# A change to a kernel

A Trainium2 kernel in raw Bass. Each change is traced through the code before it is run; then its result is given, and at the end why.

## The inputs

From the reference program:

~~~python
D_MODEL = 1024
BATCH = 1
SEQ = 1024
DEPTH = 2
CHUNK = 64
SSD_HEADS = 16
SSD_HEAD_DIM = 64
SSD_INNER = SSD_HEADS * SSD_HEAD_DIM
SSD_GROUPS = 2
SSD_STATE = 128
SSD_CONV = 4
SSD_CHUNK = CHUNK
SSD_CONV_DIM = SSD_INNER + 2 * SSD_GROUPS * SSD_STATE
SGU_BLOCK = 128
SGU_GROUPS = 8
SGU_WIDTH = 1024
SGU_GROUP_DIM = SGU_WIDTH // SGU_GROUPS
EVEN_IN = SSD_INNER + SSD_CONV_DIM + SSD_HEADS + 2 * SGU_WIDTH
EVEN_MIX = SSD_INNER + SGU_WIDTH
DIFF_HEADS = 8
DIFF_HEAD_DIM = 64
DIFF_V_DIM = 2 * DIFF_HEAD_DIM
DIFF_QK = DIFF_HEADS * 2 * DIFF_HEAD_DIM
Q_BLOCK = 128
D_FF = 4 * D_MODEL
DEEPNORM_ALPHA = (2 * DEPTH) ** 0.25
DEEPNORM_BETA = (8 * DEPTH) ** -0.25
N_EVEN = (DEPTH + 1) // 2
N_ODD = DEPTH // 2
LN_EPS = 1e-5
kernel_name = 'hybrid_ssd_sgu_diffattn_deepnorm'
~~~

The reference program's inputs, by name, type and shape:

~~~text
x: float32 [1, 1024, 1024]
even_w_in: float32 [1, 1024, 4624]
even_conv_w: float32 [1, 4, 1536]
even_conv_b: float32 [1, 1536]
even_dt_bias: float32 [1, 16]
even_a_log: float32 [1, 16]
even_d: float32 [1, 16]
even_ssd_norm_w: float32 [1, 1024]
even_sgu_ln_g: float32 [1, 1024]
even_sgu_ln_b: float32 [1, 1024]
even_sgu_w: float32 [1, 8, 128, 128]
even_sgu_b: float32 [1, 8, 128]
even_w_out: float32 [1, 2048, 1024]
odd_w_qkv: float32 [1, 1024, 3072]
odd_lambda_q1: float32 [1, 64]
odd_lambda_k1: float32 [1, 64]
odd_lambda_q2: float32 [1, 64]
odd_lambda_k2: float32 [1, 64]
odd_subln_w: float32 [1, 128]
odd_w_out: float32 [1, 1024, 1024]
ln_mix_g: float32 [2, 1024]
ln_mix_b: float32 [2, 1024]
ln_ffn_g: float32 [2, 1024]
ln_ffn_b: float32 [2, 1024]
mlp_w_up: float32 [2, 1024, 4096]
mlp_w_down: float32 [2, 4096, 1024]
~~~

## The kernel

This version passes the check below. Parts that the changes do not touch are left out, as marked.

~~~python
import math
from contextlib import ExitStack, contextmanager
import concourse.bass as bass
from concourse import mybir
F32 = mybir.dt.float32
F32R = mybir.dt.float32r
ALU = mybir.AluOpType
ACT = mybir.ActivationFunctionType
P = 128
D = 1024
SEQ = 1024
KT = D // P
TT = SEQ // P
HALF = 512
F_FF = 4 * D
HEADS = 16
HPT = 2
GROUPS = 2
TPG = KT // GROUPS
CONV = 4
CHUNK = 64
QK = D
SGU_G = 8
DIFF_H = 8
ALPHA = 4.0 ** 0.25
EPS = 1e-5
LAMBDA_INIT = 0.8 - 0.6 * math.exp(-0.3)
SCALE = 64 ** -0.5
NEG = -1e30
SHARED = 46400 // 4 + TT * D
COL_Z, COL_X = 0, D
COL_B = 2 * D
COL_C = COL_B + GROUPS * P
COL_DT = COL_C + GROUPS * P
COL_U = COL_DT + HEADS
COL_V = COL_U + D
N_DT, N_SSD = 0, 1
SSD_TILES = 2 + 2 * TPG
N_SGU = N_SSD + GROUPS * SSD_TILES
N_MLP0 = N_SGU + SGU_G
N_ATT = N_MLP0 + F_FF // P
N_MLP1 = N_ATT + 3 * DIFF_H
N_END = N_MLP1 + F_FF // P
Q_SSD = 0
Q_V = Q_SSD + KT
Q_SGU = Q_V + KT
Q_MLP0 = Q_SGU + SGU_G
Q_ATT = Q_MLP0 + F_FF // P
Q_MLP1 = Q_ATT + DIFF_H
Q_END = Q_MLP1 + F_FF // P
D_SSD = 0
D_SGU = D_SSD + KT // 2
D_MLP0 = D_SGU + SGU_G // 2
D_MLP1 = D_MLP0 + F_FF // P // 2
D_END = D_MLP1 + F_FF // P // 2
H_SGU = KT
H_MLP0 = H_SGU + SGU_G
H_MLP1 = H_MLP0 + F_FF // P
ROW_CW, ROW_CB, ROW_NW, ROW_SUB = 0, CONV * 12, CONV * 12 + 12, CONV * 12 + 20
ROWS = ROW_SUB + 1
SMALL = 11
DA, ACS, DT, DECAY, CHUNKDECAY = range(5)
ORDER = [7, 0, 6, 1, 5, 2, 4, 3]
BLOCKS = TT + 1
GROUP = ((0, 1, 6, 7), (2, 3, 4, 5))
UP_AT = {0: (0, 0), 1: (0, 1), 2: (1, 0), 3: (1, 1), 5: (2, 0), 7: (2, 1)}
UNITS = [(s, b) for gr in GROUP for s in gr for b in range(2)]
UNITS_AT = {0: (0, 0), 1: (0, 3), 2: (3, 6), 3: (6, 8), 4: (8, 10), 5: (10, 12), 6: (12, 14), 7: (14, 16)}
class Chain:
    def __init__(self, eng, sem):
        self.eng, self.sem, self.k, self.off = eng, sem, 0, 0
    def __call__(self, ins):
        ins.then_inc(self.sem, 1)
        self.k += 1
        self.eng.wait_ge(self.sem, self.off + self.k)
    @contextmanager
    def loop(self, times, steps):
        with self.eng.Fori(0, times) as i:
            off, k = self.off, self.k
            if steps:
                self.off = self.off + i * steps
            yield i
            assert self.k - k == steps, (self.k - k, steps)
            self.off, self.k = off, k + steps * times
class Index:
    def __init__(self, at, off=0, half=0):
        self.at, self.off, self.half = at, off, half
    def __add__(self, k):
        return Index(self.at + k, self.off, self.half)
    def count(self, k, per=1):
        return self.off * per + (self.at * per + k)
    @property
    def slot(self):
        return self.at % 2
    def filled(self):
        return self.half * 16 + 16 * (self.at // 2 + 1)
def build(nc, t, out):
    with ExitStack() as ctx:
        program(nc, ctx, t, out)
def program(nc, ctx, t, out):
    def sb(name, shape, dt=F32, at=None):
        return (at or ctx).enter_context(nc.sbuf_tensor(name, shape, dt))
    def sem(name):
        return ctx.enter_context(nc.semaphore(name))
    act_hi = sb("act_hi", [P, KT, SEQ], F32R)
    act_lo = sb("act_lo", [P, KT, SEQ], F32R)
    at = ExitStack()
# ... lines 108 to 116 left out
    wd_hi = sb("wd_hi", [P, 2, D], F32R)
# ... lines 118 to 129 left out
    ostat = sb("ostat", [P, 3, TT])
    def share(*tensors, at=None):
        at = at or ctx
        return [sb(name, shape, dt, at) for name, shape, dt in tensors]
    at = ExitStack()
# ... lines 135 to 144 left out
        at=tmp_at)
# ... lines 146 to 161 left out
    q_hi, q_lo, k_hi, k_lo, v_hi, v_lo, pt_hi, pt_lo = share(
        *[(f"{x}_{y}", [P, SEQ], F32R) for x in "qk" for y in ("hi", "lo")],
        *[(f"{x}_{y}", [P, TT, P], F32R) for x in ("v", "pt") for y in ("hi", "lo")], at=at)
# ... lines 165 to 172 left out
    up_ps = [ctx.enter_context(nc.psum_tensor(f"up_ps{i}", [P, SEQ], F32)) for i in range(2)]
    dn_ps = [ctx.enter_context(nc.psum_tensor(f"dn_ps{i}", [P, SEQ], F32)) for i in range(2)]
# ... lines 175 to 181 left out
    wd_in = [sem("wd_in0"), sem("wd_in1")]
    wd_rounded = sem("wd_rounded")
    wd_split = sem("wd_split")
# ... lines 185 to 249 left out
    vt_done = sem("vt_done")
    vt_rounded = sem("vt_rounded")
    v_ready = sem("v_ready")
    s_done = sem("s_done")
    ptb_done = sem("ptb_done")
    ptb_rounded = sem("ptb_rounded")
    ptb_ready = sem("ptb_ready")
    o_read = sem("o_read")
    du_done = sem("du_done")
    du_free = sem("du_free")
# ... lines 260 to 262 left out
    attn_ready = sem("attn_ready")
    pt_done = sem("pt_done")
    pt_rounded = sem("pt_rounded")
    pt_ready = sem("pt_ready")
# ... lines 267 to 269 left out
    os_dve = sem("os_dve")
# ... lines 271 to 277 left out
    def halves(x):
        return x.rearrange("p (b n) -> p b n", b=2)
    def eight(ps):
        return ps[:, :].rearrange("p (k n) -> p k n", k=KT)
    def mlp_load(eng, load, l, n0):
        with eng.Fori(0, F_FF // P // 2) as i:
            for u in range(2):
                load(Index(n0 + u, i * 2, i), t["mlp_w_up"][l], (i * 2 + u) * P)
    def mlp_strips(eng, strip, l, q0):
        with eng.Fori(0, F_FF // P // 2) as i:
            for u in range(2):
                strip(Index(q0 + u, i * 2, i), t["mlp_w_down"][l], i * 2 * P + u * P)
    def ln_load(eng, number, gname, bname, l):
        eng.wait_ge(ln_done, TT * number)
        eng.dma_start(gam[:, :], t[gname][l].partition_broadcast(P)).then_inc(ln_in, 16)
        eng.dma_start(bet[:, :], t[bname][l].partition_broadcast(P)).then_inc(ln_in, 16)
    def ln_order(number):
        return [s for gr in GROUP for s in gr] if number == 3 else list(range(TT))
    def wait_piece(eng, p):
        if p % 4 == 3:
            eng.wait_ge(v_done, TT * (p // 4 + 1))
        else:
            eng.wait_ge(v_piece, p // 4 * 3 + p % 4 + 1)
    def ebuf(s):
        w = (s + 1) * P
        return slice(0, w) if s >= 4 else slice(BLOCKS * P - w, BLOCKS * P)
    def four(ps):
        return ps.rearrange("p (k n) -> p k n", k=4)
    def hid_group(hid, gr):
        pairs = hid[:, 0, :].rearrange("p (a n) -> p a n", n=2 * P)
        return pairs[:, 0:4:3, :] if gr == 0 else pairs[:, 1:3, :]
    def group_ps(ps, gr):
        return ps.rearrange("p (a n) -> p a n", n=2 * P)
# ... lines 311 to 313 left out
        def load(n, w, col):
            if n.at >= 2:
                sp_.wait_ge(wu_split, n.count(-1))
            sp_.dma_start(wu_raw[:, n.slot], w.rearrange("(k p) n -> p k n", p=P)[:, :, bass.ds(col, P)]
                          ).then_inc(wu_in[n.slot], 16)
# ... lines 319 to 342 left out
    def _(pool):
        def strip(q, w, row):
            if q.at >= 2:
                pool.wait_ge(wd_split, q.count(-1))
            pool.dma_start(wd_raw[:, q.slot], w[bass.ds(row, P), :]).then_inc(wd_in[q.slot], 16)
        small = [
# ... lines 349 to 386 left out
        for b in range(2):
            for kp in range(KT // 2):
                q = Q_V + b * (KT // 2) + kp
                pool.wait_ge(wd_split, q - 1)
                pool.dma_start(halves(wd_raw[:, q % 2]),
                               w_in[2 * kp * P:2 * (kp + 1) * P, COL_V + b * HALF:COL_V + (b + 1) * HALF]
# ... lines 393 to 408 left out
        def att_strip(q, row):
            pool.wait_ge(wd_split, q.count(0))
            pool.dma_start(wd_raw[:, 0], w_out1[bass.ds(row, P), :]).then_inc(wd_in[q.slot], 16)
        with pool.Fori(0, DIFF_H // 2) as i:
            for u in range(2):
                att_strip(Index(Q_ATT + u, i * 2, i), i * 2 * P + u * P)
        pool.wait_ge(du_done, 2 * TT * DIFF_H)
        pool.wait_ge(wd_split, Q_MLP1)
        ln_load(pool, 3, "ln_mix_g", "ln_mix_b", 1)
        mlp_strips(pool, strip, 1, Q_MLP1)
        ln_load(pool, 4, "ln_ffn_g", "ln_ffn_b", 1)
    @block.tensor
    def _(pe):
        mm = nc.tensor.matmul
        def three(ps, hi, lo, mhi, mlo, start, stop):
            mm(ps, hi, mhi, start=start, stop=False)
            mm(ps, hi, mlo, start=False, stop=False)
            return mm(ps, lo, mhi, start=False, stop=stop)
        def up(n):
            pe.wait_ge(wu_split, n.count(1))
            for b in range(2):
                if n.at >= 2:
                    pe.wait_ge(up_free, n.count(b - 3, 2))
                for k in range(KT):
                    cut = slice(b * HALF, (b + 1) * HALF)
                    last = three(up_ps[n.slot][:, cut], wu_hi[:, n.slot, k, :], wu_lo[:, n.slot, k, :],
                                 act_hi[:, k, cut], act_lo[:, k, cut], k == 0, k == KT - 1)
                last.then_inc(up_done, 1)
        def down(d, width, q, h):
            pe.wait_ge(wd_split, q.count(width))
            for s in range(TT):
                if 8 * d.at + s >= 2:
# ... lines 441 to 483 left out
        def feature_tile(g, j, more):
            J = Index(g * TPG, j)
            xn = Index(N_SSD + g * SSD_TILES + 2, j * 2, j)
            def running_sums(head, ps):
                for c in range(TT):
                    last = mm(ps[:, c * P:(c + 1) * P], parj[:, c, DA, head:head + 1].broadcast_to([P, P]),
                              upper[:, :], start=True, stop=True, skip_group_check=True)
                last.then_inc(cum_done, 1)
# ... lines 492 to 555 left out
        for b in range(2):
            for kp in range(KT // 2):
                q = Q_V + b * (KT // 2) + kp
                pe.wait_ge(wd_split, q + 1)
                for kk in range(2):
                    k = 2 * kp + kk
# ... lines 562 to 595 left out
        def mlp(n0, q0, d0, h0):
            with pe.Fori(0, F_FF // P // 2) as i:
                for u in range(2):
                    up(Index(n0 + u, i * 2, i))
                down(Index(d0, i), 2, Index(q0, i * 2, i), Index(h0, i * 2))
# ... lines 601 to 603 left out
        pt_ps, o_ps = up_ps[0][:, 0:HALF], up_ps[0][:, HALF:SEQ]
        fill_ps, unit_ps = up_ps[1][:, 0:HALF], up_ps[1][:, HALF:SEQ]
        def up_half(n, b):
            if b == 0:
                pe.wait_ge(wu_split, n.count(1))
            pe.wait_ge(up_free, n.count(b, 2))
            for k in range(KT):
                last = three(fill_ps, wu_hi[:, n.slot, k, :], wu_lo[:, n.slot, k, :],
                             act_hi[:, k, b * HALF:(b + 1) * HALF], act_lo[:, k, b * HALF:(b + 1) * HALF],
                             k == 0, k == KT - 1)
            last.then_inc(up_done, 1)
        def scores(parity, k):
            s = ORDER[k]
            width = (s + 1) * P
            (qh, ql), (kh, kl) = qs[parity], ks[parity]
            for m in range(2):
                d = slice(m * 64, (m + 1) * 64)
                for at in range(0, width, HALF):
                    cut = slice(at, min(at + HALF, width))
                    last = three(dn_ps[m][:, cut], qh[d, s * P:(s + 1) * P], ql[d, s * P:(s + 1) * P],
                                 kh[d, cut], kl[d, cut], True, True)
            last.then_inc(s_done, 1)
        def units(H, at, to):
            for x in range(at, to):
                s, b = UNITS[x]
                pe.wait_ge(du_free, H.count(x, 2 * TT)) if H.at or x else None
                for st, mv in ((hid_hi, wd_hi), (hid_hi, wd_lo), (hid_lo, wd_hi)):
                    last = mm(unit_ps, st[:, 0, s * P:(s + 1) * P], mv[:, 0, b * HALF:(b + 1) * HALF],
                              start=(mv is wd_hi and st is hid_hi), stop=(st is hid_lo))
                last.then_inc(du_done, 1)
        def sums_of_squares(H, gr):
            pe.wait_ge(osq_done, H.count(gr + 1, 2))
            for c in range(4):
                last = mm(unit_ps[:, c:c + 1], osq[:, c * P:(c + 1) * P], ones[:, 0:1], start=True, stop=True,
                          skip_group_check=True)
            last.then_inc(osum_done, 1)
        def head(H, parity, n, down, more):
            prev = H + -1
            for k in range(TT):
                s = ORDER[k]
                K = k
                if k < TT - 1 or more:
                    pe.wait_ge(s_biased, H.count(K + 1, TT))
                    if k == TT - 1:
                        pe.wait_ge(up_free, n.count(4, 2))
                        scores(1 - parity, 0)
                    else:
                        scores(parity, k + 1)
                if k == 0:
                    pe.wait_ge(up_free, n.count(0, 2))
                    if down:
                        pe.wait_ge(du_free, prev.count(0, 2 * TT)) if prev.at else None
                    for c in range(TT):
                        last = nc.tensor.transpose(up_ps[1][:, c * P:(c + 1) * P], vT[:, c * P:(c + 1) * P],
                                                   ident[:, :])
                    last.then_inc(vt_done, 1)
                pe.wait_ge(attn_ready, H.count(K + 1, TT))
                e = e01[:, 0, ebuf(s)]
                for c in range(min(s + 1, 4)):
                    last = nc.tensor.transpose(pt_ps[:, c * P:(c + 1) * P], e[:, c * P:(c + 1) * P], ident[:, :])
                last.then_inc(pt_done, 1)
                if k == 0:
                    pe.wait_ge(v_ready, H.count(1))
                    if down:
                        sums_of_squares(prev, 1)
                at, to = UNITS_AT[k] if down else (0, 0)
                if k == 1 and down:
                    pe.wait_ge(os_dve, prev.count(2, 2))
                    pe.wait_ge(o_read, prev.count(2, 2))
                    pe.wait_ge(wd_split, Index(Q_ATT - 1, H.off).count(H.at))
                if k == 4:
                    if down:
                        pe.wait_ge(du_free, prev.count(8, 2 * TT))
                    sums_of_squares(H, 0)
                    if down:
                        pe.wait_ge(os_dve, H.count(1, 2))
                units(prev, at, min(at + 1, to))
                if more and k in UP_AT:
                    c, b = UP_AT[k]
                    up_half(n + c, b)
                if s >= 4:
                    pe.wait_ge(pt_ready, H.count(K + 1, TT))
                    for c in range(4, s + 1):
                        last = nc.tensor.transpose(pt_ps[:, (c - 4) * P:(c - 3) * P], e[:, c * P:(c + 1) * P],
                                                   ident[:, :])
                    last.then_inc(ptb_done, 1)
                units(prev, at + 1, min(at + 2, to))
                if s < 4:
                    pe.wait_ge(pt_ready, H.count(K + 1, TT))
                if k == 4:
                    pe.wait_ge(o_read, H.count(1, 2))
                if k == 0 and down:
                    pe.wait_ge(o_read, prev.count(2, 2))
                col = GROUP[k // 4].index(s) * P
                for c in range(s + 1):
                    if c == 4:
                        pe.wait_ge(ptb_ready, H.count(k // 2 + 1, 4))
                    last = three(o_ps[:, col:col + P], v_hi[:, c, :], v_lo[:, c, :], pt_hi[:, c, :], pt_lo[:, c, :],
                                 c == 0, c == s)
                if k % 4 == 3:
                    last.then_inc(o_done, 1)
                units(prev, at + 2, to)
        for c in range(3):
            for b in range(2):
                up_half(Index(N_ATT + c), b)
        pe.wait_ge(up_free, 2 * N_ATT + 4)
        scores(0, 0)
        head(Index(0), 0, Index(N_ATT + 3), False, True)
        with pe.Fori(0, DIFF_H // 2 - 1) as i:
            for u in range(2):
                head(Index(1 + u, i * 2), 1 - u, Index(N_ATT + 6 + 3 * u, i * 6, i * 3), True, True)
        head(Index(DIFF_H - 1), 1, Index(N_MLP1), True, False)
        last_head = Index(DIFF_H - 1)
        pe.wait_ge(du_free, last_head.count(0, 2 * TT))
        sums_of_squares(last_head, 1)
        pe.wait_ge(os_dve, last_head.count(2, 2))
        pe.wait_ge(wd_split, Q_MLP1)
        units(last_head, 0, 2 * TT)
        transposes(acc, 3)
        mlp(N_MLP1, Q_MLP1, D_MLP1, H_MLP1)
    @block.scalar
    def _(act):
        fn = nc.scalar.activation
        def round_up_weights(n):
            act.wait_ge(wu_in[n.slot], n.filled())
            if n.at >= 2:
                act.wait_ge(up_done, n.count(-2, 2))
            fn(wu_hi[:, n.slot], wu_raw[:, n.slot], ACT.Copy).then_inc(wu_rounded, 1)
        def round_strip(q):
            act.wait_ge(wd_in[q.slot], q.filled())
            fn(wd_hi[:, q.slot], wd_raw[:, q.slot], ACT.Copy).then_inc(wd_rounded, 1)
        def round_act(number, x):
            act.wait_ge(tr_done, TT * number + x + 1)
            s = ln_order(number)[x]
            fn(act_hi[:, :, s * P:(s + 1) * P], eight(up_ps[x % 2]), ACT.Copy).then_inc(tr_rounded, 1)
        def deviation(number, x):
            act.wait_ge(ln_var, TT * number + x + 1)
            m = moments[:, ln_order(number)[x], 2:3]
            fn(m, m, ACT.Sqrt).then_inc(ln_std, 1)
# ... lines 743 to 748 left out
        fn(feat[:, :], dn_ps[0][:, 0:ROWS], ACT.Copy)
        fn(skip[:, :], dn_ps[0][:, HALF:HALF + KT], ACT.Copy).then_inc(feat_done, 1)
        round_up_weights(Index(N_DT + 1))
        for b in range(2):
# ... lines 753 to 765 left out
        def conv_in(n, conv):
            for b in range(2):
                act.wait_ge(up_done, n.count(b + 1, 2))
                if b == 0 and conv.at >= 1:
                    act.wait_ge(conv_done, conv.count(0))
                fn(cin[:, CONV - 1 + b * HALF:CONV - 1 + (b + 1) * HALF], up_ps[n.slot][:, b * HALF:(b + 1) * HALF],
                   ACT.Copy).then_inc(up_free, 1)
        def silu_conv(conv, x):
            act.wait_ge(conv_done, conv.count(1))
            fn(x, x, ACT.Silu).then_inc(silu_done, 1)
        act.wait_ge(par_ready, 2)
        for g in range(GROUPS):
# ... lines 778 to 786 left out
            act.wait_ge(bt_done, g + 1)
            fn(b_tok[:, :, :], eight(dn_ps[0]), ACT.Copy).then_inc(bt_evac, 1)
            def feature_tile(j, more):
                J = Index(g * TPG, j)
# ... lines 791 to 795 left out
                for b in range(2):
                    act.wait_ge(up_done, (xn + 1).count(b + 1, 2))
                    fn(big[:, bass.ds(j + g * TPG, 1), b * HALF:(b + 1) * HALF],
                       up_ps[0][:, b * HALF:(b + 1) * HALF].unsqueeze(1), ACT.Silu).then_inc(up_free, 1)
                for head in range(HPT):
                    act.wait_ge(cum_done, J.count(head + 1, HPT))
# ... lines 802 to 819 left out
        for m in range(KT // 2):
# ... lines 821 to 828 left out
            if m == 0:
                act.wait_ge(acc_in, 16)
                for s in range(TT):
                    fn(acc[:, s, :], acc[:, s, :], ACT.Copy, scale=ALPHA).then_inc(acc_ready, 1)
        def v_out(b):
            for s in range(TT):
                act.wait_ge(v_done, b * TT + s + 1)
                ps = (up_ps, dn_ps)[s // 4][s % 4 // 2][:, (s % 2) * HALF:(s % 2 + 1) * HALF]
                fn(big[:, s, b * HALF:(b + 1) * HALF], ps, ACT.Gelu).then_inc(v_evac, 1)
# ... lines 838 to 848 left out
        with act.Fori(0, SGU_G // 2) as i:
            for u in range(2):
# ... lines 851 to 860 left out
                act.wait_ge(uy_ready, Index(u, i * 2).count(1))
                fn(hid_hi[:, u, :], u_t[:, :], ACT.Copy).then_inc(hid_rounded, 1)
        def mlp(n0, q0, d0, h0, l):
            def turn(i, last):
                for u in range(2):
# ... lines 866 to 873 left out
                    for b in range(2):
                        cut = slice(b * HALF, (b + 1) * HALF)
                        act.wait_ge(up_done, n.count(b + 1, 2))
                        fn(relu_h[:, b, :], up_ps[n.slot][:, cut], ACT.Relu).then_inc(up_free, 1)
                        act.wait_ge(up_free, n.count(b + 1, 2))
                        fn(hid_hi[:, u, cut], relu_h[:, b, :], ACT.Square).then_inc(sq_rounded, 1)
            turns = F_FF // P // 2
            with act.Fori(0, turns - l) as i:
                turn(i, False)
            if l:
                turn(turns - 1, True)
        def norm(number):
            for x in range(TT):
                deviation(number, x)
            if number < 4:
                for x, s in enumerate(ln_order(number)):
                    round_act(number, x)
                    fn(acc[:, s, :], acc[:, s, :], ACT.Copy, scale=ALPHA).then_inc(acc_ready, 1)
        norm(1)
        mlp(N_MLP0, Q_MLP0, D_MLP0, H_MLP0, 0)
        norm(2)
        pt_ps, o_ps = up_ps[0][:, 0:HALF], up_ps[0][:, HALF:SEQ]
        fill_ps = up_ps[1][:, 0:HALF]
        def half_out(n, c, b, parity):
            if c < 2:
                act.wait_ge(up_done, (n + c).count(b + 1, 2))
                fn((qs, ks)[c][parity][0][:, b * HALF:(b + 1) * HALF], fill_ps, ACT.Copy).then_inc(qkv_rounded, 1)
        def weights(H, k, parity):
            act.wait_ge(negmax, H.count(k + 1, TT))
            for m in range(2):
                e = e01[:, m, ebuf(ORDER[k])]
                last = fn(e, e, ACT.Exp, bias=cols[:, 2 + m:3 + m], scale=SCALE, accum_out=cols[:, 4 + m:5 + m])
            last.then_inc(e_done, 1)
        def group_out(H, gr):
            act.wait_ge(o_done, H.count(gr + 1, 2))
            fn(osq, o_ps, ACT.Square).then_inc(osq_done, 1)
            fn(hid_group(hid_hi, gr), group_ps(o_ps, gr), ACT.Copy, scale=feat[:, ROW_SUB:ROW_SUB + 1]
               ).then_inc(hid_rounded_att, 1)
        def deviations(H):
            act.wait_ge(os_ready, H.count(1))
            fn(ostat[:, 1, :], ostat[:, 1, :], ACT.Sqrt).then_inc(os_std, 1)
        def head(H, parity, n, down, more, filled):
            prev = H + -1
            for k in range(TT):
                if k and more and k - 1 in UP_AT:
                    half_out(n, *UP_AT[k - 1], 1 - parity)
                if k == 0:
                    act.wait_ge(vt_done, H.count(1))
                    fn(v_hi[:, :, :], eight(up_ps[1]), ACT.Copy).then_inc(vt_rounded, 1)
                    if down:
                        group_out(prev, 1)
                if k == 4:
                    group_out(H, 0)
                act.wait_ge(pt_done, H.count(k + 1, TT))
                w = min(ORDER[k] + 1, 4)
                fn(pt_hi[:, 0:w, :], four(pt_ps)[:, 0:w, :], ACT.Copy).then_inc(pt_rounded, 1)
                if k < TT - 1:
                    weights(H, k + 1, parity)
                elif more:
                    weights(H + 1, 0, 1 - parity)
                if k == 0 and down:
                    deviations(prev)
                    if prev.at:
                        act.wait_ge(du_done, prev.count(0, 2 * TT))
                    round_att_strip(prev)
                if ORDER[k] >= 4:
                    act.wait_ge(ptb_done, H.count(k // 2 + 1, 4))
                    w = ORDER[k] + 1
                    fn(pt_hi[:, 4:w, :], four(pt_ps)[:, 0:w - 4, :], ACT.Copy).then_inc(ptb_rounded, 1)
                if more and k in UP_AT and UP_AT[k][1] == 0:
                    round_up_weights(n + (UP_AT[k][0] + 1))
        def round_att_strip(H):
            q = Index(Q_ATT + H.at, H.off, H.half)
            act.wait_ge(wd_in[q.slot], q.filled())
            fn(wd_hi[:, 0], wd_raw[:, 0], ACT.Copy).then_inc(wd_rounded, 1)
        for c in range(3):
            n = Index(N_ATT)
            round_up_weights(n + (c + 1))
            for b in range(2):
                half_out(n, c, b, 0)
        weights(Index(0), 0, 0)
        head(Index(0), 0, Index(N_ATT + 3), False, True, False)
        with act.Fori(0, DIFF_H // 2 - 1) as i:
            for u in range(2):
                head(Index(1 + u, i * 2, i), 1 - u, Index(N_ATT + 6 + 3 * u, i * 6, i * 3), True, True, True)
        last_head = Index(DIFF_H - 1)
        head(last_head, 1, Index(N_MLP1), True, False, True)
        group_out(last_head, 1)
        deviations(last_head)
        act.wait_ge(du_done, last_head.count(0, 2 * TT))
        round_att_strip(last_head)
        norm(3)
        mlp(N_MLP1, Q_MLP1, D_MLP1, H_MLP1, 1)
        norm(4)
    @block.vector
    def _(dve):
        ts, tt, stt = nc.vector.tensor_scalar, nc.vector.tensor_tensor, nc.vector.scalar_tensor_tensor
        step = Chain(dve, dve_step)
        def split_up_weights(n):
            dve.wait_ge(wu_rounded, n.count(1))
            tt(wu_lo[:, n.slot], wu_raw[:, n.slot], wu_hi[:, n.slot], ALU.subtract).then_inc(wu_split, 1)
        def split_strip(q):
            dve.wait_ge(wd_rounded, q.count(1))
            tt(wd_lo[:, q.slot], wd_raw[:, q.slot], wd_hi[:, q.slot], ALU.subtract).then_inc(wd_split, 1)
        def split_act(number, x):
            dve.wait_ge(tr_rounded, TT * number + x + 1)
            s = ln_order(number)[x]
            cut = slice(s * P, (s + 1) * P)
            tt(act_lo[:, :, cut], eight(up_ps[x % 2]), act_hi[:, :, cut], ALU.subtract).then_inc(tr_split, 1)
        def half_stats(s, b, src):
            nc.vector.bn_stats(stats[:, s, b, :], src[:, s, b * HALF:(b + 1) * HALF]).then_inc(stats_done, 1)
        def variance(number, x, src, first=0):
            s = ln_order(number)[x]
            m = moments[:, s]
            for b in range(first, 2):
                half_stats(s, b, src)
            dve.wait_ge(stats_done, 2 * (TT * number + x + 1) if number else TT + x + 1)
            step(nc.vector.bn_aggr(m[:, 0:2], stats[:, s].rearrange("p b c -> p (b c)")))
            ts(m[:, 2:3], m[:, 1:2], EPS, None, ALU.add).then_inc(ln_var, 1)
        def add_down(d, scale=None, norm=None):
            for s in range(TT):
                dve.wait_ge(dn_done, d.count(s + 1, TT))
                if d.at:
                    dve.wait_ge(dn_free, d.count(s - TT + 1, TT))
                if scale is None:
                    ins = tt(acc[:, s, :], dn_ps[s % 2][:, :], acc[:, s, :], ALU.add)
                else:
                    ins = stt(acc[:, s, :], dn_ps[s % 2][:, :], scale(s), acc[:, s, :], ALU.mult, ALU.add)
# ... lines 1002 to 1008 left out
        def norm(number, src, gain, bias):
            dve.wait_ge(ln_in, 32 * (number + 1))
            for x, s in enumerate(ln_order(number)):
                m = moments[:, s]
                dve.wait_ge(ln_std, TT * number + x + 1)
                nc.vector.reciprocal(m[:, 3:4], m[:, 2:3])
                step(stt(src[:, s, :], src[:, s, :], m[:, 0:1], gain[:, :], ALU.subtract, ALU.mult))
                stt(src[:, s, :], src[:, s, :], m[:, 3:4], bias[:, :], ALU.mult, ALU.add).then_inc(ln_done, 1)
                if x and 0 < number < 4:
                    split_act(number, x - 1)
            if 0 < number < 4:
                split_act(number, TT - 1)
# ... lines 1021 to 1035 left out
        dve.wait_ge(sp_act, 1)
        ts(one_e, e, 1.0, None, ALU.add).then_inc(sp_dve, 1)
        dve.wait_ge(sp_dve, 1)
        step(ts(rest, one_e, -1.0, None, ALU.add))
# ... lines 1040 to 1047 left out
        def ch(x):
            return x.rearrange("p (c h) -> p c h", h=HEADS)
# ... lines 1050 to 1056 left out
        dve.wait_ge(sp_act, 5)
        tt(par[:, :, DECAY, :], par[:, :, DECAY, :], par[:, :, DT, :], ALU.mult).then_inc(par_ready, 1)
        def feature_params(tile):
            step(nc.vector.tensor_copy(parf[:, 0:CONV + 1], feat[:, 0:ROW_NW].rearrange("p (k f) -> p k f", f=12)
                                       [:, :, bass.ds(tile, 1)].squeeze(2)))
        def conv(n, x):
            dve.wait_ge(up_free, n.count(2, 2))
            step(ts(x, cin[:, 0:SEQ], parf[:, 0:1], parf[:, CONV:CONV + 1], ALU.mult, ALU.add))
            for k in range(1, CONV):
                ins = stt(x, cin[:, k:k + SEQ], parf[:, k:k + 1], x, ALU.mult, ALU.add)
                step(ins) if k < CONV - 1 else ins.then_inc(conv_done, 1)
        def decay_products(J, head):
            dve.wait_ge(mexp_done, J.count(head + 1, HPT))
            tt(mt[:, :], mt[:, :], cb[:, :], ALU.mult)
            dve.wait_ge(cexp_done, J.count(head + 1, HPT))
            tt(c_dec[:, :], c_dec[:, :], cT[:, :], ALU.mult).then_inc(mc_ready, 1)
        def tile_heads(first):
            nc.vector.tensor_copy(parj[:, :, :, :], par[:, :, :, bass.ds(first, HPT)]).then_inc(parj_ready, 1)
# ... lines 1075 to 1077 left out
        for g in range(GROUPS):
# ... lines 1079 to 1090 left out
            def feature_tile(j, more):
                J = Index(g * TPG, j)
# ... lines 1093 to 1098 left out
                for head in range(HPT):
# ... lines 1100 to 1107 left out
                    if head == 0:
# ... lines 1109 to 1117 left out
                        for c in range(2, TT):
                            for hh in range(HPT):
                                hs = slice(hh * 64, (hh + 1) * 64)
                                ins = stt(state[:, c, hs], state[:, c - 1, hs],
                                          parj[:, c - 1, CHUNKDECAY, hh:hh + 1],
                                          up_ps[1][:, (c - 1) * P + hh * 64:(c - 1) * P + (hh + 1) * 64],
                                          ALU.mult, ALU.add)
                            step(ins) if c < TT - 1 else ins.then_inc(scan_done, 1)
                    else:
                        decay_products(J, 1)
# ... lines 1128 to 1130 left out
                dve.wait_ge(y_done, J.count(HPT, HPT))
                stt(xsT[:, :], xsT[:, :], parf[:, 5:6], up_ps[0][:, :], ALU.mult, ALU.add).then_inc(y_read, 1)
                dve.wait_ge(y_read, J.count(g + 2))
                dve.wait_ge(up_free, (xn + 1).count(2, 2))
                y = big[:, bass.ds(j + g * TPG, 1), :].squeeze(1)
                tt(y, y, xsT[:, :], ALU.mult).then_inc(yg_ready, 1)
            turns = TPG - g
            with step.loop(turns, 11) as j:
# ... lines 1139 to 1147 left out
        for m in range(KT // 2):
            for c in range(2):
# ... lines 1150 to 1152 left out
                stt(hid_lo[:, c, :], big[:, j, :], feat[:, ROW_NW + j:ROW_NW + j + 1], hid_hi[:, c, :],
                    ALU.mult, ALU.subtract).then_inc(hid_ready, 1)
            if m == 0:
                dve.wait_ge(acc_ready, TT)
# ... lines 1157 to 1168 left out
        def sgu(i, norm):
            for u in range(2):
# ... lines 1171 to 1178 left out
                dve.wait_ge(mix_done, g.count(1))
                tt(u_t[:, :], u_t[:, :], dn_ps[1][:, :], ALU.mult).then_inc(uy_ready, 1)
                dve.wait_ge(hid_rounded, Index(KT + u, i * 2).count(1))
                tt(hid_lo[:, u, :], u_t[:, :], hid_hi[:, u, :], ALU.subtract).then_inc(hid_ready, 1)
            add_down(Index(D_SGU, i), norm=norm)
        with dve.Fori(0, SGU_G // 2 - 1) as i:
# ... lines 1185 to 1187 left out
        def mlp(n0, q0, d0, l):
            dve.wait_ge(acc_ready, TT * (1 + n0_round[n0]))
            def turn(i, last=False):
                for u in range(2):
                    n = Index(n0 + u, i * 2, i)
# ... lines 1193 to 1196 left out
                    for b in range(2):
                        cut = slice(b * HALF, (b + 1) * HALF)
                        dve.wait_ge(up_free, n.count(b + 1, 2))
                        tt(sq_h[:, b, :], relu_h[:, b, :], relu_h[:, b, :], ALU.mult).then_inc(sq_done, 1)
                        dve.wait_ge(sq_done, tile.count(b + 1, 2))
                        dve.wait_ge(sq_rounded, tile.count(b + 1, 2))
# ... lines 1203 to 1216 left out
        pt_ps, o_ps = up_ps[0][:, 0:HALF], up_ps[0][:, HALF:SEQ]
        fill_ps, unit_ps = up_ps[1][:, 0:HALF], up_ps[1][:, HALF:SEQ]
        def half_out(n, H, c, b, parity):
            cut = slice(b * HALF, (b + 1) * HALF)
            if c < 2:
                hi, lo = (qs, ks)[c][parity]
                dve.wait_ge(qkv_rounded, H.count(2 * c + b + 1, 4))
                tt(lo[:, cut], fill_ps, hi[:, cut], ALU.subtract).then_inc(up_free, 1)
            else:
                dve.wait_ge(up_done, (n + c).count(b + 1, 2))
                nc.vector.tensor_copy(vT[:, cut], fill_ps).then_inc(up_free, 1)
        def biased(H, k):
            w = (ORDER[k] + 1) * P
            dve.wait_ge(s_done, H.count(k + 1, TT))
            nc.vector.memset(spare[:, :], 0.0)
            for m in range(2):
                last = nc.vector.tensor_tensor_reduce(e01[:, m, ebuf(ORDER[k])], dn_ps[m][:, 0:w], tab[:, SEQ - w:SEQ],
                                                      1.0, -3e38, ALU.add, ALU.max, cols[:, m:m + 1])
            last.then_inc(s_biased, 1)
            dve.wait_ge(s_biased, H.count(k + 1, TT))
            ts(cols[:, 2:4], cols[:, 0:2], -SCALE, None, ALU.mult).then_inc(negmax, 1)
        def combine(H, k, parity):
            s = ORDER[k]
            dve.wait_ge(e_done, H.count(k + 1, TT))
            nc.vector.reciprocal(inv0[:, parity, s:s + 1], cols[:, 4:5])
            step(nc.vector.reciprocal(cols[:, 6:7], cols[:, 5:6]))
            step(stt(cols[:, 7:8], cols[:, 4:5], lam[:, 3:4], cols[:, 6:7], ALU.mult, ALU.mult))
            stt(e01[:, 0, ebuf(s)], e01[:, 1, ebuf(s)], cols[:, 7:8], e01[:, 0, ebuf(s)], ALU.mult, ALU.add
                ).then_inc(attn_ready, 1)
        def group_lo(H, gr):
            dve.wait_ge(hid_rounded_att, H.count(gr + 1, 2))
            stt(hid_group(hid_lo, gr), group_ps(o_ps, gr), feat[:, ROW_SUB:ROW_SUB + 1], hid_group(hid_hi, gr),
                ALU.mult, ALU.subtract).then_inc(o_read, 1)
        def group_sums(H, gr, parity):
            at = 4 * gr
            dve.wait_ge(osum_done, H.count(gr + 1, 2))
            for lo in range(2):
                g2 = GROUP[gr][2 * lo]
                step(tt(ostat[:, 0, g2:g2 + 2], unit_ps[:, 2 * lo:2 * lo + 2], inv0[:, parity, g2:g2 + 2], ALU.mult))
                last = tt(ostat[:, 0, g2:g2 + 2], ostat[:, 0, g2:g2 + 2], inv0[:, parity, g2:g2 + 2], ALU.mult)
            last.then_inc(os_dve, 1)
        def factors(H, parity):
            dve.wait_ge(os_dve, H.count(2, 2))
            ts(ostat[:, 1, :], ostat[:, 0, :], 1.0 / P, EPS, ALU.mult, ALU.add).then_inc(os_ready, 1)
            dve.wait_ge(os_std, H.count(1))
            step(nc.vector.reciprocal(ostat[:, 1, :], ostat[:, 1, :]))
            step(stt(ostat[:, 2, :], ostat[:, 1, :], 1.0 - LAMBDA_INIT, inv0[:, parity, :], ALU.mult, ALU.mult))
        def units(H, at, to):
            for x in range(at, to):
                s, b = UNITS[x]
                cut = slice(b * HALF, (b + 1) * HALF)
                dve.wait_ge(du_done, H.count(x + 1, 2 * TT))
                if H.at:
                    dve.wait_ge(du_free, (H + -1).count(x + 1, 2 * TT))
                stt(acc[:, s, cut], unit_ps, ostat[:, 2, s:s + 1], acc[:, s, cut], ALU.mult, ALU.add
                    ).then_inc(du_free, 1)
        def split_att_strip(H):
            dve.wait_ge(wd_rounded, Index(Q_ATT + H.at, H.off).count(1))
            tt(wd_lo[:, 0], wd_raw[:, 0], wd_hi[:, 0], ALU.subtract).then_inc(wd_split, 1)
        def head(H, parity, n, down, more, filled):
            prev = H + -1
            for k in range(TT):
                if k == 0 and filled:
                    half_out(n + -3, H, 2, 1, parity)
                if k and more and k - 1 in UP_AT:
                    half_out(n, H + 1, *UP_AT[k - 1], 1 - parity)
                if k == 0:
                    dve.wait_ge(vt_rounded, H.count(1))
                    tt(v_lo[:, :, :], eight(up_ps[1]), v_hi[:, :, :], ALU.subtract).then_inc(v_ready, 1)
                if k < TT - 1:
                    biased(H, k + 1)
                elif more:
                    step(ts(tab[:, :], tab[:, :], 0.5, None, ALU.mult))
                    dve.wait_ge(pt_done, H.count(TT, TT))
                    biased(H + 1, 0)
                if k == 0 and down:
                    group_lo(prev, 1)
                if k == 4:
                    group_lo(H, 0)
                dve.wait_ge(pt_rounded, H.count(k + 1, TT))
                w = min(ORDER[k] + 1, 4)
                tt(pt_lo[:, 0:w, :], four(pt_ps)[:, 0:w, :], pt_hi[:, 0:w, :], ALU.subtract).then_inc(pt_ready, 1)
                if k == 0 and down:
                    group_sums(prev, 1, 1 - parity)
                    factors(prev, 1 - parity)
                    split_att_strip(prev)
                if k == 4:
                    group_sums(H, 0, parity)
                at, to = UNITS_AT[k] if down else (0, 0)
                units(prev, at, min(at + 1, to))
                if ORDER[k] >= 4:
                    dve.wait_ge(ptb_rounded, H.count(k // 2 + 1, 4))
                    w = ORDER[k] + 1
                    tt(pt_lo[:, 4:w, :], four(pt_ps)[:, 0:w - 4, :], pt_hi[:, 4:w, :], ALU.subtract
                       ).then_inc(ptb_ready, 1)
                units(prev, at + 1, min(at + 2, to))
                if k < TT - 1:
                    combine(H, k + 1, parity)
                elif more:
                    combine(H + 1, 0, 1 - parity)
                units(prev, at + 2, to)
                if more and k in UP_AT and UP_AT[k][1] == 0:
                    split_up_weights(n + (UP_AT[k][0] + 1))
        for c in range(3):
            n = Index(N_ATT)
            split_up_weights(n + (c + 1))
            for b in range(2):
                half_out(n, Index(0), c, b, 0)
        biased(Index(0), 0)
        combine(Index(0), 0, 0)
        dve.wait_ge(acc_ready, 3 * TT)
        head(Index(0), 0, Index(N_ATT + 3), False, True, False)
        with step.loop(DIFF_H // 2 - 1, 46) as i:
            for u in range(2):
                head(Index(1 + u, i * 2), 1 - u, Index(N_ATT + 6 + 3 * u, i * 6, i * 3), True, True, True)
        last_head = Index(DIFF_H - 1)
        head(last_head, 1, Index(N_MLP1), True, False, True)
        group_lo(last_head, 1)
        group_sums(last_head, 1, 1)
        factors(last_head, 1)
        split_att_strip(last_head)
        for x in range(TT):
            units(last_head, 2 * x, 2 * x + 2)
            if x:
                dve.wait_ge(du_free, last_head.count(2 * x, 2 * TT))
                variance(3, x - 1, acc)
        dve.wait_ge(du_free, 2 * TT * DIFF_H)
        variance(3, TT - 1, acc)
        norm(3, acc, gam, bet)
        mlp(N_MLP1, Q_MLP1, D_MLP1, 1)
        norm(4, acc, gam, bet)
_INS = ['x', 'even_w_in', 'even_conv_w', 'even_conv_b', 'even_dt_bias', 'even_a_log', 'even_d', 'even_ssd_norm_w',
        'even_sgu_ln_g', 'even_sgu_ln_b', 'even_sgu_w', 'even_sgu_b', 'even_w_out', 'odd_w_qkv', 'odd_lambda_q1',
        'odd_lambda_k1', 'odd_lambda_q2', 'odd_lambda_k2', 'odd_subln_w', 'odd_w_out', 'ln_mix_g', 'ln_mix_b',
        'ln_ffn_g', 'ln_ffn_b', 'mlp_w_up', 'mlp_w_down']
def kernel(**inputs):
    import numpy as np
    import concourse.bacc as bacc
    from concourse.bass_utils import run_bass_kernel_spmd
    nc = bacc.Bacc("TRN2", target_bir_lowering=False, num_devices=1)
    arrays, aps = {}, {}
    for name in _INS:
        a = np.ascontiguousarray(inputs[name])
        arrays[f"in_{name}"] = a
        aps[name] = nc.dram_tensor(f"in_{name}", a.shape, mybir.dt.from_np(a.dtype), kind="ExternalInput").ap()
    out = nc.dram_tensor("out", arrays["in_x"].shape, F32, kind="ExternalOutput").ap()
# ... lines 1363 to 1366 left out
~~~

## The check

Each version is built for the chip and then run in the instruction-level simulator with its race detector on. The run must end, and the outputs must be finite and agree with the reference within bounds. A version can fail by a data race, a semaphore race, a deadlock, NaN or inf, wrong values, a read of memory that it has not written, or a refusal by the build. The simulator fills memory that was never written with NaN and refuses most reads of bytes that still belong to an earlier tile.

## Change 1, to the kernel above

~~~diff
--- before.py
+++ after.py
@@ -651,36 +651,41 @@
                         scores(parity, k + 1)
                 if k == 0:
                     pe.wait_ge(up_free, n.count(0, 2))
-                    if down:
-                        pe.wait_ge(du_free, prev.count(0, 2 * TT)) if prev.at else None
+                    pe.wait_ge(attn_ready, H.count(1, TT))
                     for c in range(TT):
                         last = nc.tensor.transpose(up_ps[1][:, c * P:(c + 1) * P], vT[:, c * P:(c + 1) * P],
                                                    ident[:, :])
-                    last.then_inc(vt_done, 1)
+                        if c % 4 == 3:
+                            last.then_inc(vt_done, 1)
                 pe.wait_ge(attn_ready, H.count(K + 1, TT))
                 e = e01[:, 0, ebuf(s)]
                 for c in range(min(s + 1, 4)):
                     last = nc.tensor.transpose(pt_ps[:, c * P:(c + 1) * P], e[:, c * P:(c + 1) * P], ident[:, :])
                 last.then_inc(pt_done, 1)
+                at, to = UNITS_AT[k] if down else (0, 0)
                 if k == 0:
-                    pe.wait_ge(v_ready, H.count(1))
+                    pe.wait_ge(v_ready, H.count(1, 2))
+                if k == 5:
                     if down:
-                        sums_of_squares(prev, 1)
-                at, to = UNITS_AT[k] if down else (0, 0)
-                if k == 1 and down:
-                    pe.wait_ge(os_dve, prev.count(2, 2))
-                    pe.wait_ge(o_read, prev.count(2, 2))
-                    pe.wait_ge(wd_split, Index(Q_ATT - 1, H.off).count(H.at))
-                if k == 4:
-                    if down:
-                        pe.wait_ge(du_free, prev.count(8, 2 * TT))
+                        pe.wait_ge(du_free, prev.count(at, 2 * TT))
                     sums_of_squares(H, 0)
-                    if down:
-                        pe.wait_ge(os_dve, H.count(1, 2))
-                units(prev, at, min(at + 1, to))
+                if k not in (0, 1, 5):
+                    units(prev, at, min(at + 1, to))
                 if more and k in UP_AT:
                     c, b = UP_AT[k]
                     up_half(n + c, b)
+                if k == 0:
+                    pe.wait_ge(v_ready, H.count(2, 2))
+                    if down:
+                        sums_of_squares(prev, 1)
+                if down and k in (1, 5):
+                    if k == 1:
+                        pe.wait_ge(os_dve, prev.count(2, 2))
+                        pe.wait_ge(o_read, prev.count(2, 2))
+                        pe.wait_ge(wd_split, Index(Q_ATT - 1, H.off).count(H.at))
+                    else:
+                        pe.wait_ge(os_dve, H.count(1, 2))
+                    units(prev, at, min(at + 1, to))
                 if s >= 4:
                     pe.wait_ge(pt_ready, H.count(K + 1, TT))
                     for c in range(4, s + 1):
@@ -912,34 +917,40 @@
         def deviations(H):
             act.wait_ge(os_ready, H.count(1))
             fn(ostat[:, 1, :], ostat[:, 1, :], ACT.Sqrt).then_inc(os_std, 1)
-        def head(H, parity, n, down, more, filled):
+        def head(H, parity, n, down, more):
             prev = H + -1
             for k in range(TT):
+                w = ORDER[k] + 1
+                def last_blocks():
+                    if w > 4:
+                        act.wait_ge(ptb_done, H.count(k // 2 + 1, 4))
+                        fn(pt_hi[:, 4:w, :], four(pt_ps)[:, 0:w - 4, :], ACT.Copy).then_inc(ptb_rounded, 1)
                 if k and more and k - 1 in UP_AT:
                     half_out(n, *UP_AT[k - 1], 1 - parity)
                 if k == 0:
-                    act.wait_ge(vt_done, H.count(1))
-                    fn(v_hi[:, :, :], eight(up_ps[1]), ACT.Copy).then_inc(vt_rounded, 1)
-                    if down:
-                        group_out(prev, 1)
+                    for b in range(2):
+                        act.wait_ge(vt_done, H.count(b + 1, 2))
+                        fn(v_hi[:, 4 * b:4 * b + 4, :], four(up_ps[1][:, b * HALF:(b + 1) * HALF]), ACT.Copy
+                           ).then_inc(vt_rounded, 1)
+                act.wait_ge(pt_done, H.count(k + 1, TT))
+                fn(pt_hi[:, 0:min(w, 4), :], four(pt_ps)[:, 0:min(w, 4), :], ACT.Copy).then_inc(pt_rounded, 1)
+                if k == 0 and down:
+                    group_out(prev, 1)
                 if k == 4:
                     group_out(H, 0)
-                act.wait_ge(pt_done, H.count(k + 1, TT))
-                w = min(ORDER[k] + 1, 4)
-                fn(pt_hi[:, 0:w, :], four(pt_ps)[:, 0:w, :], ACT.Copy).then_inc(pt_rounded, 1)
+                if k not in UP_AT:
+                    last_blocks()
                 if k < TT - 1:
                     weights(H, k + 1, parity)
                 elif more:
                     weights(H + 1, 0, 1 - parity)
+                if k in UP_AT:
+                    last_blocks()
                 if k == 0 and down:
                     deviations(prev)
                     if prev.at:
                         act.wait_ge(du_done, prev.count(0, 2 * TT))
                     round_att_strip(prev)
-                if ORDER[k] >= 4:
-                    act.wait_ge(ptb_done, H.count(k // 2 + 1, 4))
-                    w = ORDER[k] + 1
-                    fn(pt_hi[:, 4:w, :], four(pt_ps)[:, 0:w - 4, :], ACT.Copy).then_inc(ptb_rounded, 1)
                 if more and k in UP_AT and UP_AT[k][1] == 0:
                     round_up_weights(n + (UP_AT[k][0] + 1))
         def round_att_strip(H):
@@ -952,12 +963,12 @@
             for b in range(2):
                 half_out(n, c, b, 0)
         weights(Index(0), 0, 0)
-        head(Index(0), 0, Index(N_ATT + 3), False, True, False)
+        head(Index(0), 0, Index(N_ATT + 3), False, True)
         with act.Fori(0, DIFF_H // 2 - 1) as i:
             for u in range(2):
-                head(Index(1 + u, i * 2, i), 1 - u, Index(N_ATT + 6 + 3 * u, i * 6, i * 3), True, True, True)
+                head(Index(1 + u, i * 2, i), 1 - u, Index(N_ATT + 6 + 3 * u, i * 6, i * 3), True, True)
         last_head = Index(DIFF_H - 1)
-        head(last_head, 1, Index(N_MLP1), True, False, True)
+        head(last_head, 1, Index(N_MLP1), True, False)
         group_out(last_head, 1)
         deviations(last_head)
         act.wait_ge(du_done, last_head.count(0, 2 * TT))
@@ -1273,40 +1284,43 @@
         def split_att_strip(H):
             dve.wait_ge(wd_rounded, Index(Q_ATT + H.at, H.off).count(1))
             tt(wd_lo[:, 0], wd_raw[:, 0], wd_hi[:, 0], ALU.subtract).then_inc(wd_split, 1)
-        def head(H, parity, n, down, more, filled):
+        def head(H, parity, n, down, more):
             prev = H + -1
             for k in range(TT):
-                if k == 0 and filled:
-                    half_out(n + -3, H, 2, 1, parity)
+                w = ORDER[k] + 1
+                def first_blocks():
+                    dve.wait_ge(pt_rounded, H.count(k + 1, TT))
+                    tt(pt_lo[:, 0:min(w, 4), :], four(pt_ps)[:, 0:min(w, 4), :], pt_hi[:, 0:min(w, 4), :], ALU.subtract
+                       ).then_inc(pt_ready, 1)
                 if k and more and k - 1 in UP_AT:
                     half_out(n, H + 1, *UP_AT[k - 1], 1 - parity)
                 if k == 0:
-                    dve.wait_ge(vt_rounded, H.count(1))
-                    tt(v_lo[:, :, :], eight(up_ps[1]), v_hi[:, :, :], ALU.subtract).then_inc(v_ready, 1)
+                    for b in range(2):
+                        dve.wait_ge(vt_rounded, H.count(b + 1, 2))
+                        tt(v_lo[:, 4 * b:4 * b + 4, :], four(up_ps[1][:, b * HALF:(b + 1) * HALF]),
+                           v_hi[:, 4 * b:4 * b + 4, :], ALU.subtract).then_inc(v_ready, 1)
+                if k % 2 == 0:
+                    first_blocks()
+                if k == 4:
+                    group_lo(H, 0)
                 if k < TT - 1:
                     biased(H, k + 1)
                 elif more:
                     step(ts(tab[:, :], tab[:, :], 0.5, None, ALU.mult))
                     dve.wait_ge(pt_done, H.count(TT, TT))
                     biased(H + 1, 0)
+                if k % 2:
+                    first_blocks()
                 if k == 0 and down:
                     group_lo(prev, 1)
-                if k == 4:
-                    group_lo(H, 0)
-                dve.wait_ge(pt_rounded, H.count(k + 1, TT))
-                w = min(ORDER[k] + 1, 4)
-                tt(pt_lo[:, 0:w, :], four(pt_ps)[:, 0:w, :], pt_hi[:, 0:w, :], ALU.subtract).then_inc(pt_ready, 1)
-                if k == 0 and down:
-                    group_sums(prev, 1, 1 - parity)
-                    factors(prev, 1 - parity)
-                    split_att_strip(prev)
-                if k == 4:
+                if k == 5:
                     group_sums(H, 0, parity)
                 at, to = UNITS_AT[k] if down else (0, 0)
                 units(prev, at, min(at + 1, to))
-                if ORDER[k] >= 4:
+                if k == TT - 1 and more:
+                    half_out(n, H + 1, *UP_AT[k], 1 - parity)
+                if w > 4:
                     dve.wait_ge(ptb_rounded, H.count(k // 2 + 1, 4))
-                    w = ORDER[k] + 1
                     tt(pt_lo[:, 4:w, :], four(pt_ps)[:, 0:w - 4, :], pt_hi[:, 4:w, :], ALU.subtract
                        ).then_inc(ptb_ready, 1)
                 units(prev, at + 1, min(at + 2, to))
@@ -1314,6 +1328,10 @@
                     combine(H, k + 1, parity)
                 elif more:
                     combine(H + 1, 0, 1 - parity)
+                if k == 0 and down:
+                    group_sums(prev, 1, 1 - parity)
+                    factors(prev, 1 - parity)
+                    split_att_strip(prev)
                 units(prev, at + 2, to)
                 if more and k in UP_AT and UP_AT[k][1] == 0:
                     split_up_weights(n + (UP_AT[k][0] + 1))
@@ -1325,12 +1343,12 @@
         biased(Index(0), 0)
         combine(Index(0), 0, 0)
         dve.wait_ge(acc_ready, 3 * TT)
-        head(Index(0), 0, Index(N_ATT + 3), False, True, False)
+        head(Index(0), 0, Index(N_ATT + 3), False, True)
         with step.loop(DIFF_H // 2 - 1, 46) as i:
             for u in range(2):
-                head(Index(1 + u, i * 2), 1 - u, Index(N_ATT + 6 + 3 * u, i * 6, i * 3), True, True, True)
+                head(Index(1 + u, i * 2), 1 - u, Index(N_ATT + 6 + 3 * u, i * 6, i * 3), True, True)
         last_head = Index(DIFF_H - 1)
-        head(last_head, 1, Index(N_MLP1), True, False, True)
+        head(last_head, 1, Index(N_MLP1), True, False)
         group_lo(last_head, 1)
         group_sums(last_head, 1, 1)
         factors(last_head, 1)
~~~

### Trace

1. The diff, hunk by hunk.
 - PE `head`, k=0: the `du_free` wait before the vT transposes becomes `attn_ready, H.count(1, TT)`. `vt_done` gets two increments per head, one per 512-column bank of `up_ps[1]`.
 - PE, rest: `v_ready` is waited in halves. `sums_of_squares(prev, 1)` moves behind `up_half`. `sums_of_squares(H, 0)` moves from k=4 to k=5. The first unit at k=1 and k=5 moves behind `up_half`.
 - ACT `head`: `v_hi` is copied in two halves. The pt_hi copy precedes `group_out`. `last_blocks` precedes `weights` at k=4 and 6.
 - DVE `head`: `v_lo` in halves; `first_blocks` before `biased` at even k, after it at odd k; `group_sums(H, 0)` at k=5; `half_out(2,1)` at k=7 of the head before; `group_sums(prev,1)`, `factors`, `split_att_strip` after `combine`.
 - The call sites drop `filled`.

2. Banks. Each `up_ps` is [P, 1024] fp32, 4 KiB, so two 2 KiB banks. `pt_ps` and `o_ps` are the banks of `up_ps[0]`; `fill_ps` and `unit_ps` those of `up_ps[1]`. The Trainium skill's PSUM page makes two engines in one bank and quadrant an error, so each half needs its own guard.

3. Does the vT transpose overwrite `unit_ps` while DVE still reads it? The old guard counted `du_free`. The new one is `attn_ready` H·8+1, incremented by `combine(H, 0)` in DVE's k=7 of head H-1. There `UNITS_AT[7]` is (14, 16): units 14 and 15 are issued before `combine`, and `at + 2` to 16 is empty. `combine` contains `step(...)` waits on DVE's own later instructions, and the skill gives VectorE as strict FIFO, with a held or drained pipe between instructions. The units' PSUM reads therefore end before its last `stt`. For H=1 no units precede, but `group_sums(0, 0)` read the bank at k=5, also earlier. For H=0 the pre-loop `combine` raises the count to 1. Closed.

4. Is the fill bank free at that point? `pe.wait_ge(up_free, n.count(0, 2))` needs 2n. The last of those is `half_out(…,2,1)`, formerly at k=0 of the new head, now `if k == TT - 1 and more`. Head 0's come from the loop over c in range(3), which does all six halves. Heads 0 to 6 have `more`, so heads 1 to 7 get theirs. At H=6, n is N_ATT+9+12 = N_ATT+21, and +3 gives N_MLP1, the last head's n. All six halves per head remain, in order (0,0)…(2,1). vT is written before that `up_free`, so the transposes read complete data.

5. Can k=7 deadlock? PE: scores(H+1,0), pt transposes, unit 14, `up_half(n+2,1)`, unit 15, PV. DVE: tab, `pt_done` 8, biased, `first_blocks`, unit 14, half_out (needs that `up_half`), unit 15, combine. PE's unit 15 needs only du_free 15. ACT does pt_hi before `weights(H+1,0)`. No cycle.

6. The halves of v. `if c % 4 == 3: last.then_inc(vt_done, 1)` gives 2H+1 after c=3 and 2H+2 after c=7. ACT waits `H.count(b + 1, 2)`, the same numbers; DVE waits `vt_rounded` likewise and raises `v_ready` to 2H+1, 2H+2. ACT reads the fill bank while PE writes the other. PE's `up_half` at k=0 follows `v_ready` 2H+1, which implies both ACT's and DVE's reads of the fill bank. `sums_of_squares(prev, 1)` follows 2H+2. PV follows both. Overwriting `v_hi` is safe: TensorE completes matmuls in program order, and `vt_done` comes after the previous head's PV. With `more` false only the `up_half` disappears.

7. k=0 as a whole, middle head H=3. PE: vT, pt_done, v_ready 7, up_half, v_ready 8, wait osq_done 6, sums, pt_ready, ptb transposes. ACT: v halves, pt_hi, `group_out(2,1)` (o_done 6 from the previous k=7), weights(1), last_blocks, deviations. DVE: v_lo halves, first_blocks, biased(1), group_lo, ptb subtraction, combine(1), group_sums, factors, strip. weights(1) needs negmax from biased(1), which precedes. DVE's ptb_rounded needs ACT's last_blocks, which precedes deviations. deviations needs `os_ready` from `factors`, behind `combine(1)`, whose e_done ACT has already given. No cycle.

8. k=1: PE now does `up_half(n,1)` before waiting os_dve. It needs up_free 2n+1, from DVE's half_out opening k=1, after all of k=0. DVE's k=0 needs from PE only k=0 work and scores already issued. Then unit 0 waits os_dve 2H, o_read 2H and wd_split, all still present. In the rolled u=0 body prev.at is 0, so unit 0 skips `du_free`, yet os_dve and step 3 order it. Closed.

9. k=4 and k=5. At k=4 unit 8 needs du_free 8 and unit 9 needs 9; the bank no longer holds sums then. PE's `o_read` H.count(1,2) comes from group_lo, after DVE's first_blocks, which needs pt_rounded, issued by ACT before `group_out(H,0)`. At k=5 PE waits `prev.count(10)`, units 8 and 9 both read, then writes sums. After `up_half`, `os_dve` 2H+1 precedes unit 10. DVE's k=5 runs group_sums before unit 10. `up_half(2,0)` needs up_free from half_out (1,1) at DVE's k=4. For H=0, `at` is 0 and the next write of that bank is step 3's. No cycle and no overlap.

10. `osq` and `hid`. Sums for group 0 at k=5 read `osq`; ACT rewrites it only after o_done of group 1, PE's k=7. `group_out(H,0)` at k=4 rewrites hid blocks 0,1,6,7; units 0 to 7 are issued by k=3 before the PV whose increment it awaits. For group 1, units 14 and 15 precede the k=7 PV.

11. Do the swaps of `first_blocks` and `biased` expose e01? biased(H,2) at k=1 writes [0:896]; k=0's ptb transposes ended before DVE's ptb_rounded wait. biased(3) at k=2 writes [896:1152], over k=1's [1024:1152], whose pt_done was implied by k=1's first_blocks. At k=7 the explicit `pt_done` wait remains. Each PE use of `pt_ps` still follows pt_ready or ptb_ready.

12. Even k: first_blocks needs pt_rounded(k+1), which ACT reaches before weights(k+1). ACT's early last_blocks at k=4 and 6 waits ptb_done; PE needs pt_ready, which DVE gives at once since k is even. At k=0 and 2 last_blocks stays after weights, whose negmax comes from biased without needing ptb.

13. The step count: combine 2×8, group_sums 2×2, factors 2, tab 1, so 23 per head, 46 per trip as asserted. `inv0`: combine(H,1) writes parity, the delayed group_sums and factors read 1-parity, rewritten only at k=7. `four(up_ps[1][:, …])` has the shape `four(pt_ps)` has, and ACT and DVE may read PSUM.

14. Lines left out (mlp, transposes, down) carry no changed semaphore that is printed. The riskiest access is the transpose into `unit_ps` without `du_free`; `pe.wait_ge(attn_ready, H.count(1, TT))` closes it, since combine follows unit 15. No fault was found, so the forecast is that the version passes.

Verdict before the run: it passes the check (chance of passing: 88 in 100).

### Result

The version failed with a data race.

~~~text
RaceCondition: Single-core race (core 0)
WRITE(wd_hi) without proper synchronization with prior op READ(wd_hi) which is PE instruction #9590, but this WRITE is only synchronized with PE instructions through #9550.
Prior Instruction I-4943 :  PE Matmult out=[dt.float32@up_ps1_set+512:[[1024, 128], [1, 512]]] in=[dt.float32r@wd_hi_set:[[2048, 128], [1, 512]], dt.float32r@hid_lo_set:[[2048, 128], [1, 128]]] start_tensor_calc=False stop_tensor_calc=True tile_size=(128, 128) tile_position=(0, 0)  update:S[du_done]++1
Current Instruction I-6565 : ACT Activation wait:S[wd_in0]>=512 out=[dt.float32r@wd_hi_set:[[2048, 128], [1, 1024]]] in=[dt.float32@wd_raw_set:[[2048, 128], [1, 1024]], 0, 1, 0] func=ActivationFunctionType.Copy  update:S[wd_rounded]++1
~~~

## Trying a fix

The message sets ACT's write of `wd_hi`, waiting for `wd_in0` 512, against PE read #9590; ACT is ordered only through #9550. 512 is 16 * 32, so the strip is q = 62, rounded in head 7 for head 6. The read has column 0 of `hid_lo` and `wd_hi`: unit 0. Before it PE waits for `wd_split` 55 + 7 = 62, but strip 62 raises the count to 63. Formerly `combine(H, 1)` followed `split_att_strip(prev)`, so `attn_ready` hid the short count. The change puts the split after `combine`. Heads 1 to 6 are still held by `up_half` at k=1; head 7 has no `up_half`. The wait must count the strip itself, Q_ATT + H. Correcting that keeps the new DVE order; the tail's wait for `Q_MLP1` is already right.

~~~diff
--- before.py
+++ after.py
@@ -683,5 +683,5 @@
                         pe.wait_ge(os_dve, prev.count(2, 2))
                         pe.wait_ge(o_read, prev.count(2, 2))
-                        pe.wait_ge(wd_split, Index(Q_ATT - 1, H.off).count(H.at))
+                        pe.wait_ge(wd_split, Index(Q_ATT, H.off).count(H.at))
                     else:
                         pe.wait_ge(os_dve, H.count(1, 2))
~~~

Head 7 now waits for 63, which follows ACT's write of `wd_hi` and DVE's write of `wd_lo`. The new risk is a deadlock. DVE's split needs PE's k=0 sums, ACT's `deviations` and the strip load, all before unit 0; the load needs only the preceding split. For heads 1 to 6 the `up_free` wait at k=1 already requires this split. The remaining doubt is a later fault in head 7 that the race hid. Chance of passing: 90 in 100.

The patched version passed the check.

The run confirms that counting the strip itself closes the race and that the longer wait does not deadlock. No second fault showed behind it. It is a simulator result; the patched version was not run on a chip. The patch cures the fault and adds no order beyond the need: only the read of an unfinished strip is lost, while the rest of the change stays. The printed tail wait, `pe.wait_ge(wd_split, Q_MLP1)`, already counts its strip and needs no mending.

## Why change 1 failed

The deciding rule is the code's own counting: `wd_split` rises once per strip, so strip q is ready at q + 1. A wait for a lower count orders nothing for that strip. Before the change, the order of DVE's k=0 supplied what the count lacked. `os_dve` cannot replace it, since `group_sums` raises it ahead of the strip. A chip could give wrong values: the Trainium skill's overview says engines synchronize only through semaphores, and unit 0 could multiply head 5's strip or a mixture.

The trace in hindsight. Step 8 went wrong in its conclusion "Closed". The waits are there, "os_dve 2H, o_read 2H and wd_split, all still present"; the step checked that the `wd_split` wait existed but never computed its value.

Step 8's other support was `up_half` and its `up_free` 2n+1, which exists only with `more`. Step 6 noted of k=0 that "With `more` false only the `up_half` disappears", which holds there; step 8 did not ask what the same loss at k=1 takes away in head 7.

Step 7 placed `combine(1)` before the strip yet looked only for a cycle. It missed that `attn_ready` 8H+2 thereby stopped covering the split. The forecast of step 14 fell with these. The printed `Index.count`, `split_att_strip` and the final `head(last_head, 1, Index(N_MLP1), True, False)` showed it before any run.

To carry over. When a change moves a producer behind another increment on its engine, recompute the value of each wait meant to guard it, since a count one short may have been covered by the old order. Repeat this for the peeled last call, where a flag such as `more` removes a wait that orders the loop's trips.
